# A change to a kernel

A Trainium2 kernel in raw Bass for eight cores. Each change is traced through the code before it is run; then its result is given, and at the end why.

## The inputs

From the reference program:

~~~python
D_MODEL = 2048
BATCH = 1
SEQ = 512
DEPTH = 2
N_A_LAYERS = DEPTH // 2
N_B_LAYERS = DEPTH - N_A_LAYERS
EPS = 1e-6
ROPE_THETA = 500000.0
Q_BLOCK = 128
NEG = -1e30
MLA_HEADS = 16
MLA_Q_LORA = 512
MLA_KV_LORA = 512
MLA_NOPE = 128
MLA_ROPE = 64
MLA_QK = MLA_NOPE + MLA_ROPE
MLA_V = 128
MLA_WIDTH = MLA_HEADS * MLA_V
MLA_IN = MLA_Q_LORA + MLA_KV_LORA + MLA_ROPE + MLA_WIDTH
SWA_HEADS = 32
SWA_KV_HEADS = 8
SWA_GROUP = SWA_HEADS // SWA_KV_HEADS
SWA_HEAD_DIM = 64
SWA_ROPE = SWA_HEAD_DIM // 4
SWA_WINDOW = 128
SWA_WIDTH = SWA_HEADS * SWA_HEAD_DIM
SWA_KV_WIDTH = SWA_KV_HEADS * SWA_HEAD_DIM
SWA_IN = 2 * SWA_WIDTH
kernel_name = 'yoco_mla_swa_sink_hybrid'
_drawn_inputs = setup_inputs
def setup_inputs(seed: int = 0) -> dict:
    key = jax.random.key(seed)
    ks = jax.random.split(key, 24)
    f32 = jnp.float32
    def w(k, shape, fan_in):
        return jax.random.normal(k, shape, f32) * (fan_in ** -0.5)
    def gain(k, shape):
        return 1.0 + 0.02 * jax.random.normal(k, shape, f32)
    nA, nB = N_A_LAYERS, N_B_LAYERS
    x = jax.random.normal(ks[0], (BATCH, SEQ, D_MODEL), f32)
    offsets = jax.random.randint(ks[1], (BATCH, 1), 0, 4096, dtype=jnp.int32)
    positions = offsets + jnp.arange(SEQ, dtype=jnp.int32)[None, :]
    return {
        'x': x,
        'positions': positions,
        'a_norm': gain(ks[2], (nA, D_MODEL)),
        'a_w_in': w(ks[3], (nA, D_MODEL, MLA_IN), D_MODEL),
        'a_q_latent_norm': gain(ks[4], (nA, MLA_Q_LORA)),
        'a_w_q_up': w(ks[5], (nA, MLA_Q_LORA, MLA_HEADS * MLA_QK), MLA_Q_LORA),
        'a_kv_latent_norm': gain(ks[6], (nA, MLA_KV_LORA)),
        'a_w_kv_up': w(ks[7], (nA, MLA_KV_LORA, MLA_HEADS * (MLA_NOPE + MLA_V)), MLA_KV_LORA),
        'a_q_head_norm': gain(ks[8], (nA, MLA_QK)),
        'a_k_head_norm': gain(ks[9], (nA, MLA_QK)),
        'a_w_o': w(ks[10], (nA, MLA_WIDTH, D_MODEL), MLA_WIDTH),
        'kv_norm': gain(ks[11], (D_MODEL,)),
        'kv_w': w(ks[12], (D_MODEL, 2 * SWA_KV_WIDTH), D_MODEL),
        'kv_k_head_norm': gain(ks[13], (SWA_HEAD_DIM,)),
        'b_norm': gain(ks[14], (nB, D_MODEL)),
        'b_w_in': w(ks[15], (nB, D_MODEL, SWA_IN), D_MODEL),
        'b_q_head_norm': gain(ks[16], (nB, SWA_HEAD_DIM)),
        'b_sinks': 0.5 * jax.random.normal(ks[17], (nB, SWA_HEADS), f32),
        'b_w_o': w(ks[18], (nB, SWA_WIDTH, D_MODEL), SWA_WIDTH),
    }
def setup_inputs(seed=0):
    import zlib
    import numpy as np
    out = dict(_drawn_inputs(seed))
    spreads = {}
    factors = {'a_norm': 8.0,
     'a_q_latent_norm': 8.0,
     'a_kv_latent_norm': 8.0,
     'a_q_head_norm': 8.0,
     'a_k_head_norm': 8.0,
     'kv_norm': 8.0,
     'kv_k_head_norm': 8.0,
     'b_norm': 8.0,
     'b_q_head_norm': 8.0,
     'b_sinks': 196.972}
    for name, (base, spread) in spreads.items():
        noise = np.random.default_rng([zlib.crc32(name.encode()), seed]).standard_normal(out[name].shape)
        drawn = base * np.exp(spread * noise) if base else spread * noise
        out[name] = __import__('jax').numpy.asarray(drawn.astype(out[name].dtype))
    for name, factor in factors.items():
        out[name] = (out[name] * factor).astype(out[name].dtype)
    return out
~~~

## The kernel

This version passes the check below. Parts that the changes do not touch are left out, as marked.

~~~python
from contextlib import ExitStack
import concourse.bass as bass
from concourse import mybir
import numpy as np
ALU = mybir.AluOpType
ACT = mybir.ActivationFunctionType
F32 = mybir.dt.float32
F32R = mybir.dt.float32r
BF16 = mybir.dt.bfloat16
I32 = mybir.dt.int32
AX_X = mybir.AxisListType.X
N_CORES = 8
P = 128
S = 512
D = 2048
KD = D // P
OWN = S // N_CORES
BAND = 128
WIN = OWN + BAND
HT = WIN // 2
# ... lines 21 to 25 left out
A_HEADS = 16
LORA = 512
KL = LORA // P
NOPE = 128
# ... lines 30 to 35 left out
A_GRP = 4
GROUPS_A = A_HEADS // A_GRP
TT = S // P
# ... lines 39 to 44 left out
PAIRS_B = B_HEADS // 2
QW = B_HEADS * HD
KW = B_KV * HD
NB = D // S
KVW_UNITS = 16
POOL_EVERY = 4
UW = 1024
G_RING = 3
Q_RING = 4
RING_A = 6
LAST_A = 2 * RING_A
RING_B = 10
RING = RING_B + LAST_A
AHEAD = 3
ARENA = 207 * 1024
C_IDENT, C_PERM, C_ONES, C_COS, C_SIN, C_STACK, C_INV, C_HEAD, C_PAIR, C_END = (
    0, 128, 256, 384, 512, 640, 704, 706, 850, 994)
G_A, G_KV, G_B, G_QA, G_KVA, G_QN, G_KN, G_QR, G_KR, G_SINK, G_BK, G_BQ, G_END = (
    0, 16, 32, 48, 52, 56, 57, 58, 59, 60, 76, 140, 204)
TAB = S + WIN
TAB_PARTS = 4
FREQS = ROPE // 2
# ... lines 67 to 73 stand in the diff
def head_of(i):
    return i - i // 3 - 1
def queries_after(j):
    u = j - 3 - (j > 9)
# ... lines 78 to 80 left out
def two_pi_parts():
    parts, rest = [], TWO_PI
    for _ in range(3):
        q = 2.0 ** (np.floor(np.log2(rest)) - 7)
        parts.append(float(np.floor(rest / q) * q))
        rest -= parts[-1]
    return parts + [float(np.float32(rest))]
class Plan:
    def __init__(self):
# ... lines 90 to 103 stand in the diff
            if queries_after(j):
                add("qup", 1)
        for g in range(GROUPS_A):
            add("kup", 2)
# ... lines 108 to 114 stand in the diff
            count += 1
            self.used.append(count)
        count = len(self.src)
        self.slot = [r % RING_A for r in range(count)]
        self.before = [r - RING_A if r >= RING_A else None for r in range(count)]
        self.loads = [16 * (r // RING_A + 1) for r in range(count)]
        self.plain, self.place = [], {}
        for i in range(KVW_UNITS):
            self.plain += [("kvw", i), ("bin", i)]
        self.plain += [("bin", i) for i in range(KVW_UNITS, 16 * NB)]
        self.plain += [("wob", i) for i in range(8 * NB)]
        for u, source in enumerate(self.plain):
# ... lines 127 to 138 stand in the diff
    plan = Plan()
    with ExitStack() as ctx:
        base = (nc.sbuf_base + 31) // 32 * 32
        ctx.enter_context(nc.sbuf_tensor("arena", [P, ARENA // 4], F32))
        def place(offset, *buffers):
            made = []
            for name, shape, dt in buffers:
                width = int(np.prod(shape[1:])) * (2 if dt == BF16 else 4)
                made.append(nc.alloc_sbuf_tensor_at(name, shape, dt, offset=base + offset))
                offset += (width + 31) // 32 * 32
            assert offset <= ARENA - 64, (buffers[-1][0], offset)
            return *made, offset
        (cst, ident_bf, mask_a, mask_b, gains, qgain, nsink, rq, qsum, mx, nmx, minus_half, mean_q, mean_k, ss_w, ss_k, factor,
         kr_mean, k_ss, k_mean, rk, den, rden, r1, cos_k, nsin_k,
         ssk, rkb, ssq, rqb, nmxb, denb, eskb, rdenb, high_a, raw_a, at_x) = place(
# ... lines 154 to 157 left out
            ("mean_q", [P, 2], F32), ("mean_k", [P, TT], F32), ("ss_w", [P, 2, 2], F32), ("ss_k", [P, TT, 2], F32), ("factor", [P, 4, TT], F32), ("kr_mean", [P, TT], F32),
# ... lines 159 to 162 left out
            ("high_a", [P, RING_A, UW], F32R), ("raw_a", [P, RING_A, UW], F32))
        low_a, _ = place(at_x - 4 * RING_A * UW, ("low_a", [P, RING_A, UW], F32R))
        ident, perm, ones = (cst[:, c:c + P] for c in (C_IDENT, C_PERM, C_ONES))
        stack = cst[:, C_STACK:C_INV]
        xk_hi, xk_lo, at_x1 = place(at_x, ("xk_hi", [P, KD, S], F32R), ("xk_lo", [P, KD, S], F32R))
        xk_raw, _ = place(at_x + 4 * KD * S, ("xk_raw", [P, KD, S], F32))
        qn, at_b, = place(at_x, ("qn", [P, A_HEADS, 2 * WIN], F32R))
        c_hi, c_lo, qr, v_tok, prob_t, end = place(
            at_b, ("c_hi", [P, KL, S], F32R), ("c_lo", [P, KL, S], F32R), ("qr", [P, A_HEADS, WIN], F32R),
            ("v_tok", [P, S // P, A_GRP * VD], F32), ("prob_t", [P, 4 * WIN], F32))
        assert end <= at_x1
        at_v = end - 4 * 4 * WIN - 4 * 4 * S
        raw_b, end = place(at_b, ("raw_b", [P, RING_B, UW], F32))
        assert end <= at_x1
        raw_c, _ = place(at_x - 8 * RING_A * UW, ("raw_c", [P, LAST_A, UW], F32))
        xq, at_t = place(at_x1, ("xq", [P, 2, KD, WIN], F32R))
        xq_raw, _ = place(at_x1 + 4 * KD * WIN, ("xq_raw", [P, KD, WIN], F32))
        kr_raw, kr0, krg, kr_t1, end = place(
            at_v, *((n, [P, S], F32) for n in ("kr_raw", "kr0", "krg", "kr_t1")))
        assert end <= at_x1
        k_hi, k_lo, k_tok, prob, end = place(
            at_x1, ("k_hi", [P, 2, S], F32R), ("k_lo", [P, 2, S], F32R), ("k_tok", [P, TT, A_GRP * NOPE], F32),
            ("prob", [P, 2, 2, S], F32))
        assert end <= at_t
        xkv, end = place(at_x1, ("xkv", [P, KD, WIN], F32))
        gate, cq_raw, at_th, = place(at_t, ("gate", [P, KD, WIN], F32), ("cq_raw", [P, KL, WIN], F32))
        sq_c, ckv, end = place(at_t, ("sq_c", [P, 2, S], F32), ("ckv", [P, KL, S], F32))
        assert end <= at_t + 4 * KD * WIN
        cq_sq, _ = place(at_th, ("cq_sq", [P, KL, WIN], F32))
# ... lines 192 to 201 stand in the diff
            ("rot", [P, 2, WIN], F32))
        k_sq, kr_h, kr_l, end = place(
            at_s + 4 * S, ("k_sq", [P, S], F32), ("kr_h", [P, 2, S], F32R), ("kr_l", [P, 2, S], F32R))
        pos_i, pos_f, angle, turn, red, fix, sines, cosines, end2 = place(
# ... lines 206 to 211 stand in the diff
            ("acc_own", [P, 2 * OWN], F32), ("kb_h", [P, B_KV, WIN], F32R), ("kb_l", [P, B_KV, WIN], F32R),
            ("kv_half", [P, KW], F32))
        v_b, kt, kt_sq, k_dup, kp, end = place(
            at_x, ("v_b", [P, 2, KW], F32), ("kt", [P, 2, KW], F32), ("kt_sq", [P, 2, KW], F32),
            ("k_dup", [P, 2, B_KV, 2, HD], F32), ("kp", [P, 4 * B_HEADS * BH], F32))
        assert end <= at_b
        pt_b, end = place(at_x + 4 * 2 * KW, ("pt_b", [P, PAIRS_B, 2, P], F32))
        assert end <= at_b
        qt, tmp_q, q_sq_b, q_st, end = place(
            at_t, ("qt", [P, QW], F32), ("tmp_q", [P, 2, S], F32), ("q_sq_b", [P, S], F32),
            ("q_st", [P, PAIRS_B, 2, OWN], F32R))
        assert end <= at_t + 2 * 4 * KD * WIN
        og_b, _ = place(at_t, ("og_b", [P, KD, OWN], F32))
        y, _ = place(at_t + 4 * (QW + 2 * S + S), ("y", [P, NB, S], F32))
        p_b, g_tmp, th_b, h_b, end = place(
            at_x1, ("p_b", [P, PAIRS_B, WIN], F32), ("g_tmp", [P, G_RING, S], F32), ("th_b", [P, S], F32),
            ("h_b", [P, S], F32))
        assert end <= at_t
        bank = [ctx.enter_context(nc.psum_tensor(f"bank{n}", [P, S], F32)) for n in range(8)]
        def sem(name):
            return ctx.enter_context(nc.semaphore(name))
        ld = [sem(f"ld{n}") for n in range(RING_A)]
        ld_b = [sem(f"ld_b{n}") for n in range(RING)]
        s_used_b = sem("s_used_b")
        s_pos, s_cst, s_gains, s_masks, s_store = (sem(n) for n in (
            "s_pos", "s_cst", "s_gains", "s_masks", "s_store"))
# ... lines 238 to 244 stand in the diff
            "s_sum", "s_mean", "s_pow", "s_diag", "s_spread", "s_rq"))
        s_cqsq, s_cqn, s_cqh, s_cql = (sem(n) for n in ("s_cqsq", "s_cqn", "s_cqh", "s_cql"))
        s_sqc, s_cn, s_ch, s_cl = (sem(n) for n in ("s_sqc", "s_cn", "s_ch", "s_cl"))
        s_gm, s_th, s_gate = sem("s_gm"), sem("s_th"), sem("s_gate")
        s_red, s_sin, s_spr, s_tab, s_tabt, s_tabs = (sem(n) for n in (
            "s_red", "s_sin", "s_spr", "s_tab", "s_tabt", "s_tabs"))
        s_krg, s_krp, s_krrot, s_krt, s_krtok, s_krsq, s_krsum = (sem(n) for n in (
            "s_krg", "s_krp", "s_krrot", "s_krt", "s_krtok", "s_krsq", "s_krsum"))
        s_qsq, s_qg, s_qp, s_rot, s_qrh, s_qrl, s_qh, s_ql, s_qs, s_qsc, s_rqt, s_rqm, s_rqn = (sem(n) for n in (
            "s_qsq", "s_qg", "s_qp", "s_rot", "s_qrh", "s_qrl", "s_qh", "s_ql", "s_qs", "s_qsc", "s_rqt", "s_rqm", "s_rqn"))
        s_k, s_kc, s_kss, s_kmean, s_rk, s_ksc, s_ktr, s_kh, s_kd = (sem(n) for n in (
            "s_k", "s_kc", "s_kss", "s_kmean", "s_rk", "s_ksc", "s_ktr", "s_kh", "s_kd"))
        s_sc, s_max, s_exp, s_rden, s_pn = (sem(n) for n in ("s_sc", "s_max", "s_exp", "s_rden", "s_pn"))
        s_pt, s_pt_a, s_pt_d, s_pv, s_of, s_ogh, s_ogl = (sem(n) for n in (
            "s_pt", "s_pt_a", "s_pt_d", "s_pv", "s_of", "s_ogh", "s_ogl"))
        s_v, s_va, s_vd = sem("s_v"), sem("s_va"), sem("s_vd")
        s_x1sq, s_x1h, s_acc1, s_accd, s_x1t, s_x1tok, s_sum1, s_mean1, s_r1 = (sem(n) for n in (
            "s_x1sq", "s_x1h", "s_acc1", "s_accd", "s_x1t", "s_x1tok", "s_sum1", "s_mean1", "s_r1"))
        s_kvh, s_kt, s_vb, s_ktsq, s_ssk, s_rkb, s_kro, s_kdup, s_kbt, s_kbh, s_kbl = (sem(n) for n in (
            "s_kvh", "s_kt", "s_vb", "s_ktsq", "s_ssk", "s_rkb", "s_kro", "s_kdup", "s_kbt", "s_kbh", "s_kbl"))
        s_qsb, s_ssq, s_rqb, s_qro, s_qt, s_qsth, s_qstl = (sem(n) for n in ("s_qsb", "s_ssq", "s_rqb", "s_qro", "s_qt", "s_qsth", "s_qstl"))
        s_sb, s_nmxb, s_expb, s_pb, s_ptb, s_ptb_e, s_pvb = (sem(n) for n in (
            "s_sb", "s_nmxb", "s_expb", "s_pb", "s_ptb", "s_ptb_e", "s_pvb"))
        s_gt, s_thb, s_ogb, s_y = (sem(n) for n in ("s_gt", "s_thb", "s_ogb", "s_y"))
        block = ctx.enter_context(nc.Block())
        N_CKV, N_KR, N_CQ = 0, KL, KL + 1
        N_PH = N_CQ + KL
        gates_at, queries_at = [], []
        for j in range(KD):
            gates_at.append(N_PH + len(gates_at) + len(queries_at))
            for i in queries_after(j):
                queries_at.append(N_PH + len(gates_at) + len(queries_at))
# ... lines 277 to 279 left out
        def low_part(r):
            return (s_lo_pool if plan.pool_low[r] else s_lo), plan.low[r]
# ... lines 282 to 293 left out
        def raw(r, n):
            return raw_a[:, plan.slot[r], 0:n]
        def high(r):
            return high_a[:, plan.slot[r], :]
        def low(r):
# ... lines 299 to 301 left out
        def plain(u):
# ... lines 303 to 305 left out
            slot = plan.slot[last_a(n - RING_B)]
# ... lines 307 to 309 left out
        def unit(name, i):
            return plan.start[name][i]
        def used(r):
            return plan.used[plan.w_of[r]]
        def out_count(n):
            if n <= N_KR:
                return used(unit("ckv", 2 * (n - N_CKV) + 1))
            if n < N_PH:
                return used(unit("cq", 2 * (n - N_CQ) + 1))
            if n in gates_at:
                return used(unit("gate", 2 * gates_at.index(n) + 1))
            if n in queries_at:
                i = queries_at.index(n)
                r = unit("qup", i // 2)
                return plan.half[plan.w_of[r]] if i % 2 == 0 else used(r)
            if n < N_BIN:
                return used(unit("wo", 2 * (n - N_WO) + 1))
# ... lines 327 to 331 left out
        def tile_ready(engine, name, signal, g, t):
            if t < TT - 1:
                engine.wait_ge(signal, (TT - 1) * g + t + 1)
            else:
                engine.wait_ge(s_used, used(unit(name, 2 * g + 1)))
        def split_end(name, i):
            return min(unit(name, i) + 1 + AHEAD, len(plan.src))
        def end_cq(j):
            return split_end("cq", 2 * j + 1)
        def end_gate(j):
            return split_end("gate", 2 * j + 1)
        def end_ckv(j):
            return split_end("ckv", 2 * j + 1)
        def end_qup(i):
            return split_end("qup", i // 2)
        def end_head(h):
            return unit("kup", 0) + 6 + h
# ... lines 349 to 351 left out
        def _(sp):
            sp.dma_start(gains[:, :], io["gains"]).then_inc(s_gains, 16)
            def residual(m):
                sp.wait_ge(s_of, 4 * m + 4)
                sp.dma_start(x_res[:, 4 * m:4 * m + 4, :], io["x_res"][:, 4 * m:4 * m + 4, :]).then_inc(s_res[m], 16)
            def load_plain(u):
                if u >= RING:
                    sp.wait_ge(s_used_b, u - RING + 1)
                elif u >= RING_B:
                    sp.wait_ge(s_used, used(last_a(u - RING_B)))
                elif u == 0:
                    sp.wait_ge(s_used, used(unit("vup", 2 * GROUPS_A - 1)))
                elif u == 4:
                    sp.wait_ge(s_sc, 2 * A_HEADS)
                elif u == 7:
# ... lines 367 to 391 stand in the diff
                    for u in range(4):
                        load_plain(u)
                if name == "wo" and RING_A <= i < 2 * RING_A:
# ... lines 395 to 397 left out
            for u in range(RING_B, len(plan.plain)):
                load_plain(u)
            for g in range(NB):
                sp.wait_ge(s_y, g + 1)
                sp.dma_start(io["out"][:, g * S:(g + 1) * S], y[0:OWN, g, :]).then_inc(s_store, 16)
            sp.wait_ge(s_store, 16 * NB)
        @block.gpsimd
        def _(pool):
            chain = [0]
            def link(ins):
                chain[0] += 1
                ins.then_inc(s_chain_p, 1)
                pool.wait_ge(s_chain_p, chain[0])
            link(nc.gpsimd.memset(minus_half[:, :], -0.5))
            def inverse_root(dst, src, n):
                return nc.gpsimd.tensor_tensor(dst, src, minus_half[0:src.shape[0], 0:n], ALU.pow)
            def factors(n, rows, tiles):
                pool.wait_ge(s_mean, n + 1)
                inverse_root(factor[0:rows, n, 0:tiles], factor[0:rows, n, 0:tiles], tiles).then_inc(s_pow, 1)
            def whole_turns(quarter):
                link(nc.gpsimd.tensor_scalar(turn[:, :], angle[:, :], 1.0 / TWO_PI, quarter, ALU.mult, ALU.add))
                link(nc.gpsimd.tensor_scalar(turn[:, :], turn[:, :], MAGIC, MAGIC, ALU.add, ALU.subtract))
                src = angle
                for piece in two_pi_parts():
                    link(nc.gpsimd.tensor_scalar(fix[:, :], turn[:, :], -piece, 1.0, ALU.mult, ALU.mult))
                    link(nc.gpsimd.tensor_tensor(red[:, :], fix[:, :], src[:, :], ALU.add))
                    src = red
# ... lines 425 to 442 left out
            factors(F_X, HT, 2)
            factors(F_Q, HT, 2)
            done = [0]
            def splits(end):
                while done[0] < end:
                    r = done[0]
                    if plan.pool_low[r]:
                        pool.wait_ge(s_hi, r + 1)
                        nc.gpsimd.tensor_tensor(low(r), raw(r, UW), high(r).bitcast(F32),
                                                ALU.subtract).then_inc(s_lo_pool, 1)
                    done[0] += 1
# ... lines 454 to 457 left out
            def scaled_keys(h):
# ... lines 459 to 464 left out
                at = h % A_GRP * NOPE
                by = rk[:, g % 2, :, h % A_GRP].unsqueeze(2).to_broadcast([P, TT, P])
                nc.gpsimd.tensor_tensor(k_tok[:, :, at:at + NOPE], k_tok[:, :, at:at + NOPE], by, ALU.mult)
                nc.gpsimd.tensor_tensor(kr_s[:, h % 2, :, :], kr_tok[:, :, :], by, ALU.mult).then_inc(s_ksc, 1)
            pool.wait_ge(s_rqm, 1)
            v = rq[0:HT, :, :].rearrange("p t h -> p (t h)")
# ... lines 471 to 474 left out
            for h in range(A_HEADS):
                if h + 2 < A_HEADS:
                    scaled_keys(h + 2)
                for t in range(2):
                    pool.wait_ge(s_rden, 2 * h + t + 1)
                    v = prob[0:HT, h % 2, t, :]
                    c = 2 * (h % 2) + t
                    nc.gpsimd.tensor_scalar(v, v, rden[0:HT, c:c + 1], 1.0, ALU.mult, ALU.mult).then_inc(s_pn, 1)
            for j in range(KD):
                splits(end_wo(j))
# ... lines 485 to 503 left out
        def _(act):
            def copy(dst, src, scale=None):
                if scale is None:
                    return nc.scalar.activation(dst, src, ACT.Copy)
                return nc.scalar.activation(dst, src, ACT.Copy, scale=scale)
            def square(dst, src):
                return nc.scalar.activation(dst, src, ACT.Square)
            done = [0]
# ... lines 512 to 528 stand in the diff
                out_ready(n)
                if n >= 3:
                    act.wait_ge(s_pd, n - 2)
                copy(tmp[:, n % 3, :], out_bank(n)[:, WIN:2 * WIN]).then_inc(s_pa, 1)
            act.wait_ge(s_gains, 16)
            copy(qgain[:, 1:2], gains[:, G_QR:G_QR + 1], A_SCALE)
            def key_input_high(n):
                act.wait_ge(ld_b[n], 16)
# ... lines 537 to 539 left out
            def query_input_high(n):
                act.wait_ge(ld_b[XK_UNITS + n], 16)
# ... lines 542 to 544 left out
            for i in range(2):
                splits(i + 1)
                for n in range(XK_UNITS // 2 * i, XK_UNITS // 2 * (i + 1)):
                    key_input_high(n)
            for j in range(KL):
                splits(end_ckv(j))
                out_ready(N_CKV + j)
# ... lines 552 to 561 stand in the diff
                    copy(mask_a[:, :, :], masks_f[:, 0:2 * S].rearrange("p (t s) -> p t s", t=2))
                    copy(mask_b[:, :], masks_f[:, 2 * S:2 * S + WIN])
# ... lines 564 to 569 stand in the diff
                    nc.scalar.activation(v[:, :], v[:, :], ACT.Sin).then_inc(s_sin, 1)
            def tables_out():
                act.wait_ge(s_spr, 2 * TAB_PARTS)
                for q in range(TAB_PARTS):
                    copy(sin_t[:, q * TW:(q + 1) * TW], bank[4 + q][:, 0:TW])
                    copy(cos_t[:, q * TW:(q + 1) * TW], bank[4 + q][:, TW:2 * TW]).then_inc(s_tab, 1)
# ... lines 576 to 580 left out
            def latents_high(j):
                act.wait_ge(s_cn, j + 1)
                copy(c_hi[:, j, :], ckv[:, j, :]).then_inc(s_ch, 1)
# ... lines 584 to 587 left out
            def queries_gained(i):
                act.wait_ge(s_pd, queries_at[i] + 1)
                p, h = pair_of(i), head_of(i)
                if p is not None:
# ... lines 592 to 599 left out
            def latent_query_squares(j):
                act.wait_ge(s_pd, N_CQ + j + 1)
                square(cq_sq[:, j, :], cq_raw[:, j, :]).then_inc(s_cqsq, 1)
# ... lines 603 to 608 stand in the diff
                else:
                    latent_query_squares(j - 1)
                if j == 1:
                    table_sines()
                if j == 3:
                    latent_query_squares(j)
                    for k in range(KL):
# ... lines 616 to 618 left out
            for j in range(KD):
                splits(end_gate(j))
                second_half(gates_at[j])
                if j == 2:
                    act.wait_ge(s_cqn, 1)
                    copy(cq[:, :, 0:WIN], cq_raw[:, :, :]).then_inc(s_cqh, 1)
                if j == 9:
                    gate_tanh(0)
                for i in queries_after(j):
                    splits(end_qup(i))
# ... lines 629 to 656 left out
            splits(end_head(-1) - 1)
            act.wait_ge(s_cl, KL)
# ... lines 659 to 664 left out
            def probs(h):
                for t in range(2):
# ... lines 667 to 670 left out
                    nc.scalar.activation(prob[0:HT, h % 2, t, :], bank[2 + t][0:HT, :], ACT.Exp,
                                         bias=nmx[0:HT, c:c + 1], scale=rq[0:HT, t, h:h + 1],
                                         accum_out=den[0:HT, c:c + 1]).then_inc(s_exp, 1)
# ... lines 674 to 678 left out
            def gated_high(h):
                act.wait_ge(s_of, h + 1)
                copy(qn[:, h, 0:WIN], of[:, h % 2, :]).then_inc(s_ogh, 1)
# ... lines 682 to 758 left out
            def stack_high(b):
                act.wait_ge(s_qt, b + 1)
                src = bank[4 + 2 * b][:, :].rearrange("p (h s) -> p h s", s=OWN)
                copy(q_st[0:HD, 8 * b:8 * b + 8, 0, :], src[0:HD])
                copy(q_st[HD:P, 8 * b:8 * b + 8, 1, :], src[HD:P]).then_inc(s_qsth, 1)
# ... lines 764 to 827 left out
        def _(dve):
            chain = [0]
            def link(ins):
                chain[0] += 1
                ins.then_inc(s_chain_d, 1)
                dve.wait_ge(s_chain_d, chain[0])
            def rest(dst, src, high, scale=None):
                if scale is None:
                    return nc.vector.tensor_tensor(dst, src, high.bitcast(F32), ALU.subtract)
                return nc.vector.scalar_tensor_tensor(out=dst, in0=src, scalar=scale, in1=high.bitcast(F32),
                                                      op0=ALU.mult, op1=ALU.subtract)
            def spread(n, rows, tiles):
# ... lines 840 to 842 left out
                for t in range(tiles):
                    ins = nc.vector.tensor_scalar(diag[0:rows, t, 0:rows], ident[0:rows, 0:rows],
                                                  factor[0:rows, n, t:t + 1], None, ALU.mult)
                ins.then_inc(s_diag, 1)
# ... lines 847 to 853 stand in the diff
            def splits(end):
                while done[0] < end:
                    split(done[0])
                    done[0] += 1
            def join(n, dst):
                dve.wait_ge(s_pa, pa_count(n))
                return nc.vector.tensor_tensor(dst, out_bank(n)[:, 0:WIN], tmp[:, n % 3, :], ALU.add)
            def pa_count(n):
                if n < N_WO:
                    return n + 1 - KL
                return n + 1 - KL - KD
# ... lines 865 to 876 left out
            def query_input_low(n):
                dve.wait_ge(s_xh, XK_UNITS + n + 1)
                for k in range(XQ_CH * n, XQ_CH * n + XQ_CH):
                    ins = rest(xq[:, 1, k, :], xq_raw[:, k, :], xq[:, 0, k, :], gains[:, G_A + k:G_A + k + 1])
                ins.then_inc(s_xl, 1)
            for i in range(2):
                splits(i + 1)
# ... lines 884 to 890 stand in the diff
                link(nc.vector.tensor_scalar(mean_q[0:HT, :], mean_q[0:HT, :], EPS, None, ALU.mult))
            def query_mean():
                dve.wait_ge(s_sum, KL + 1)
# ... lines 894 to 900 stand in the diff
                link(nc.vector.tensor_scalar(mean_k[:, :], mean_k[:, :], EPS, None, ALU.mult))
            def queries_scaled():
                dve.wait_ge(s_spread, F_Q + 1)
                for k in range(KL):
# ... lines 905 to 908 left out
            def latents_out(j):
                dve.wait_ge(s_sqc, j + 1)
                nc.vector.tensor_copy(ckv[:, j, :], bank[(N_CKV + j) % 2][:, :]).then_inc(s_pd, 1)
            def latents_mean():
                dve.wait_ge(s_sum, KL)
                nc.vector.scalar_tensor_tensor(out=factor[:, F_C, :], in0=bank[5][:, 0:TT], scalar=1.0 / LORA,
# ... lines 915 to 924 stand in the diff
            splits(end_ckv(3))
            spread(F_K, P, TT)
            latents_out(3)
            splits(end_ckv(KL))
# ... lines 929 to 932 left out
            def latents_normalized(j):
                if j == 0:
                    dve.wait_ge(s_spread, F_C + 1)
                nc.vector.scalar_tensor_tensor(out=ckv[:, j, :], in0=ckv[:, j, :],
                                               scalar=gains[:, G_KVA + j:G_KVA + j + 1], in1=bank[2][:, :],
                                               op0=ALU.mult, op1=ALU.mult).then_inc(s_cn, 1)
            def rotary_keys():
                dve.wait_ge(s_krg, 1)
                dve.wait_ge(s_tab, TAB_PARTS)
                nc.vector.tensor_tensor(kr_t1[:, :], krg[:, :], cos_t[:, 0:S], ALU.mult)
                dve.wait_ge(s_krp, 1)
                link(nc.vector.tensor_tensor(kr_raw[:, :], bank[7][:, :], sin_t[:, 0:S], ALU.mult))
# ... lines 945 to 949 left out
            def rotate(p):
# ... lines 951 to 955 left out
                nc.vector.tensor_tensor(rt1[:, :], q_g[:, p % Q_RING, :], cos_t[:, S:TAB], ALU.mult)
                dve.wait_ge(s_qp, p + 1)
                link(nc.vector.tensor_tensor(rt2[:, :], bank[4 + p % 2][:, 0:WIN], sin_t[:, S:TAB], ALU.mult))
# ... lines 959 to 964 left out
            def queries_joined(i):
                if i >= Q_RING:
                    dve.wait_ge(s_qsq, i + 1 - Q_RING)
                    if pair_of(i - Q_RING) is not None:
# ... lines 969 to 972 left out
            def gate_scaled(b):
                dve.wait_ge(s_pd, gates_at[8 * b + 7] + 1)
                v = gate[:, 8 * b:8 * b + 8, :]
                nc.vector.tensor_tensor(v, v, r_q[:, :].unsqueeze(1).to_broadcast([P, 8, WIN]),
# ... lines 977 to 982 left out
            def latents_low(k):
                dve.wait_ge(s_ch, k + 1)
                rest(c_lo[:, k, :], ckv[:, k, :], c_hi[:, k, :]).then_inc(s_cl, 1)
# ... lines 986 to 997 left out
            for j in range(KD):
# ... lines 999 to 1003 left out
                if j == 5:
                    dve.wait_ge(s_cl, KL)
# ... lines 1006 to 1011 left out
                if j == 1:
                    dve.wait_ge(s_spread, F_X + 1)
                    nc.vector.tensor_copy(r_q[:, :], bank[2][:, 0:WIN]).then_inc(s_rq, 1)
                if j == 2:
                    dve.wait_ge(s_cqh, 1)
                    rest(cq[:, :, WIN:2 * WIN], cq_raw[:, :, :], cq[:, :, 0:WIN]).then_inc(s_cql, 1)
# ... lines 1018 to 1076 left out
            def reciprocals(h):
                for t in range(2):
                    c = 2 * (h % 2) + t
                    dve.wait_ge(s_exp, 2 * h + t + 1)
                    nc.vector.reciprocal(rden[0:HT, c:c + 1], den[0:HT, c:c + 1]).then_inc(s_rden, 1)
# ... lines 1082 to 1093 left out
            def gated_low(h):
                dve.wait_ge(s_ogh, h + 1)
                rest(qn[:, h, WIN:2 * WIN], of[:, h % 2, :], qn[:, h, 0:WIN]).then_inc(s_ogl, 1)
# ... lines 1097 to 1120 left out
            for j in range(KD):
# ... lines 1122 to 1125 left out
                dve.wait_ge(s_used, out_count(n))
# ... lines 1127 to 1205 left out
            def stack_low(b):
                dve.wait_ge(s_qsth, b + 1)
                src = bank[4 + 2 * b][:, :].rearrange("p (h s) -> p h s", s=OWN)
                heads = slice(8 * b, 8 * b + 8)
                rest(q_st[HD:P, heads, 0, :], src[0:HD], q_st[0:HD, heads, 0, :])
                rest(q_st[0:HD, heads, 1, :], src[HD:P], q_st[HD:P, heads, 1, :]).then_inc(s_qstl, 1)
# ... lines 1212 to 1283 left out
            for g in range(NB):
# ... lines 1285 to 1288 left out
                dve.wait_ge(s_pa, n + 1 - KL - KD)
# ... lines 1290 to 1293 left out
        def _(pe):
# ... lines 1295 to 1297 left out
            def bank_free(n):
# ... lines 1299 to 1311 left out
                elif n >= 2:
                    if n - 2 >= N_BIN + NB:
                        pe.wait_ge(s_pa, n - 1 - KL - KD)
                    if not N_BIN + NB <= n - 2 < N_WOB:
                        pe.wait_ge(s_pd, pd_count(n - 2))
            def window_chunk(n, tiles, acts, before=lambda k: None):
                dst = out_bank(n)
                bank_free(n)
                for k, (r, at) in enumerate(tiles):
# ... lines 1321 to 1337 left out
                    if last or tiles[k + 1][0] != r:
                        ins.then_inc(s_used, 1)
# ... lines 1340 to 1357 left out
            def spread_tables():
                pe.wait_ge(s_sin, 2)
                for n, (v, at) in enumerate(((sines, C_SIN), (cosines, C_COS))):
                    for q in range(TAB_PARTS):
                        rows = slice(q * FREQS, (q + 1) * FREQS)
# ... lines 1363 to 1374 left out
            for j in range(KL + 1):
                n = N_CKV + j
                bank_free(n)
                for k in range(KD):
# ... lines 1379 to 1386 left out
                    if k % 8 == 7:
                        mm.then_inc(s_used, 1)
# ... lines 1389 to 1393 left out
            pe.wait_ge(s_xl, XK_UNITS + XQ_UNITS)
# ... lines 1395 to 1402 left out
            def query_sums(i):
                pe.wait_ge(s_qsq, i + 1)
                if pair_of(i) is not None:
                    at = C_PAIR + A_HEADS - 2 * pair_of(i)
                else:
                    at = C_HEAD + A_HEADS - head_of(i)
# ... lines 1409 to 1439 left out
            for j in range(KD):
                window_chunk(gates_at[j], rows_of("gate", j), inputs)
                if j == 0:
                    pe.wait_ge(s_cqsq, KL)
                    token_sums(bank[3], [cq_sq[:, c, :] for c in range(KL)], HT)
                    pe.wait_ge(s_cn, KL)
# ... lines 1446 to 1454 left out
            def tokens_group(name, signal, g, free, dst):
                rs = [unit(name, 2 * g + i) for i in range(2)]
                slots = [weights(r) for r in rs]
                for t in range(TT):
                    free(t)
                    for k in range(KL):
# ... lines 1461 to 1463 left out
                        if t == TT - 1 and k % 2:
                            mm.then_inc(s_used, 1)
# ... lines 1466 to 1491 left out
            def key_transposes(h):
# ... lines 1493 to 1497 left out
                at = h % A_GRP * NOPE
# ... lines 1499 to 1515 left out
            def transposed_probs(h):
                pe.wait_ge(s_pn, 2 * h + 2)
                for b in range(2):
                    if h:
                        pe.wait_ge(s_pt_d if b else s_pt_a, h)
                    for k in range(2):
                        for t in range(2):
                            at = k * WIN + t * HT
# ... lines 1524 to 1539 left out
            pe.wait_ge(s_cl, KL)
# ... lines 1541 to 1570 left out
            for table, dst in ((cos_t, bank[6]), (sin_t, bank[7])):
                for t, at in enumerate((0, WIN - P)):
                    mm = nc.tensor.transpose(dst[:, t * P:(t + 1) * P], table[:, S + at:S + at + P], ident)
# ... lines 1574 to 1587 left out
            def stream_sums():
                pe.wait_ge(s_accd, 1)
                pe.wait_ge(s_tabs, 1)
                nc.tensor.matmul(bank[6][:, 0:1], acc_1[:, 0:BAND], ones[:, 0:1], start=True, stop=True)
                nc.tensor.matmul(bank[6][:, 1:2], acc_own[:, :], ones[:, 0:1], start=True,
# ... lines 1593 to 1599 stand in the diff
                w = landed("kvw", i)
                if i == 8:
                    pe.wait_ge(s_x1tok, KD // 4)
                halo, own = bank[2 + 2 * (i // 8)], bank[3 + 2 * (i // 8)]
# ... lines 1604 to 1638 left out
            def transposed_b(m):
# ... lines 1640 to 1647 left out
                for a in range(2):
                    for c in range(2):
                        at = a * 2 * P + c * P
                        mm = nc.tensor.transpose(probs_bank(m)[:, at:at + P],
# ... lines 1652 to 1663 left out
            def gate_columns(g):
                pe.wait_ge(s_pa, N_BIN + NB + g + 1 - KL - KD)
                pe.wait_ge(s_ptb_e, 7 + g // 2)
                for f in range(4):
                    at = (4 * g + f) % 8 * OWN
# ... lines 1669 to 1671 left out
            def keys_transposed(b):
# ... lines 1673 to 1677 left out
                for g in range(2):
                    for t in range(2):
                        at, n = g * WIN + t * BAND, OWN if t else BAND
# ... lines 1681 to 1784 left out
def build(nc):
    io = {n: nc.dram_tensor(f"in_{n}", s, I32 if n == "pos" else F32, kind="ExternalInput").ap()
          for n, s in _SHAPES.items()}
    io["out"] = nc.dram_tensor("out", (OWN, D), F32, kind="ExternalOutput").ap()
    trunk(nc, io)
def kernel(x, positions, a_norm, a_w_in, a_q_latent_norm, a_w_q_up, a_kv_latent_norm, a_w_kv_up,
# ... lines 1791 to 1804 left out
    def rows(v):
# ... lines 1806 to 1836 left out
~~~

## The check

Each version is built for the chip and then run in the instruction-level simulator with its race detector on. The run must end, and the outputs must be finite and agree with the reference within bounds. A version can fail by a data race, a semaphore race, a deadlock, NaN or inf, wrong values, a read of memory that it has not written, or a refusal by the build. The simulator fills memory that was never written with NaN and refuses most reads of bytes that still belong to an earlier tile.

## Change 1, to the kernel above

~~~diff
--- before.py
+++ after.py
@@ -67,7 +67,9 @@
 TW = TAB // TAB_PARTS
 XQ_UNITS, XQ_CH = 4, 4
 XK_UNITS, XK_CH = 8, 2
-INPUTS = ("xw", "xs")
+SQ_RING = 3
+SQUARES = [("xs", i) for i in range(2 * TT)] + [("xw", i) for i in range(4)]
+SQUARES_AFTER = {3: 3, 5: 1, 6: 1, 7: 1, 8: 1, 9: 1, 10: 1, 11: 1, 12: 1, 13: 1}
 F_K, F_C, F_X, F_Q = 0, 1, 2, 3
 def pair_of(i):
     return i // 3 if i % 3 == 0 else None
@@ -90,14 +92,7 @@
         self.src, self.start = [], {}
         self.w_of, self.used, self.half = [], [], {}
         add = self.add
-        add("ckv", 3)
-        for i in range(TT):
-            add("xs", 2)
-            add("ckv", 1)
-        for i in range(2):
-            add("xw", 2)
-            add("ckv", 1)
-        add("ckv", 1)
+        add("ckv", 2 * KL + 2)
         add("cq", 2 * KL)
         for j in range(KD):
             add("gate", 2)
@@ -108,7 +103,7 @@
             add("vup", 2)
         add("wo", 2 * KD)
         count = 0
-        for w, (name, _) in enumerate(s for s in self.src if s[0] not in INPUTS):
+        for w, (name, _) in enumerate(self.src):
             if name == "qup":
                 count += 1
                 self.half[w] = count
@@ -127,12 +122,11 @@
             self.place[source] = u
         self.pool_low = [r >= self.start["wo"][0] + 2 * POOL_EVERY and r % POOL_EVERY == 0
                          for r in range(len(self.src))]
-        self.low = [sum(self.pool_low[r] == self.pool_low[q] and self.src[q][0] not in ("xw", "xs")
-                        for q in range(r + 1)) for r in range(len(self.src))]
+        self.low = [sum(self.pool_low[r] == self.pool_low[q] for q in range(r + 1)) for r in range(len(self.src))]
     def add(self, name, count):
         index = self.start.setdefault(name, [])
         for _ in range(count):
-            self.w_of.append(None if name in INPUTS else sum(w is not None for w in self.w_of))
+            self.w_of.append(len(self.w_of))
             index.append(len(self.src))
             self.src.append((name, len(index) - 1))
 def trunk(nc, io):
@@ -192,10 +186,11 @@
         th, end = place(at_th, ("th", [P, KD // 2, WIN], F32))
         kr_s, end2 = place(at_th, ("kr_s", [P, 2, TT, P], F32))
         assert end2 <= end
-        (tmp, r_q, diag, cos_t, sin_t, cq, of, at_s) = place(
+        (tmp, r_q, diag, cos_t, sin_t, at_cq) = place(
             end + 12 * S, ("tmp", [P, 3, WIN], F32), ("r_q", [P, WIN], F32),
             ("diag", [P, TT, P], F32), ("cos_t", [P, TAB], F32),
-            ("sin_t", [P, TAB], F32), ("cq", [P, KL, 2 * WIN], F32R), ("of", [P, 2, WIN], F32))
+            ("sin_t", [P, TAB], F32))
+        cq, of, at_s = place(at_cq, ("cq", [P, KL, 2 * WIN], F32R), ("of", [P, 2, WIN], F32))
         kr_tok, kr_sq, q_raw, q_sq, q_g, rt1, rt2, rot, end = place(
             at_s, ("kr_tok", [P, TT, P], F32), ("kr_sq", [P, S], F32), ("q_raw", [P, Q_RING, WIN], F32),
             ("q_sq", [P, Q_RING, WIN], F32), ("q_g", [P, Q_RING, WIN], F32), ("rt1", [P, WIN], F32), ("rt2", [P, WIN], F32),
@@ -206,6 +201,8 @@
             at_s, ("pos_i", [P, TW], I32), *((n, [P, TW], F32) for n in (
                 "pos_f", "angle", "turn", "red", "fix", "sines", "cosines")))
         masks_f, end2 = place(end2, ("masks_f", [P, 2 * S + WIN], F32))
+        sq_raw = [place(at, (f"sq_raw{n}", [P, UW], F32))[0]
+                  for n, at in enumerate((at_th + 4 * KL * WIN, at_th + 4 * KL * WIN + 4 * UW, at_cq))]
         x_res, x1, x1_tok, xb, x1_sq, acc_1, acc_own, kb_h, kb_l, kv_half, end = place(
             at_t, ("x_res", [P, KD, WIN], F32), ("x1", [P, KD, WIN], F32), ("x1_tok", [P, D], F32),
             ("xb", [P, KD, OWN], F32), ("x1_sq", [P, 2, WIN], F32), ("acc_1", [P, WIN], F32),
@@ -238,7 +235,7 @@
         s_res = [sem(f"s_res{n}") for n in range(4)]
         s_hi, s_lo, s_lo_pool, s_used = sem("s_hi"), sem("s_lo"), sem("s_lo_pool"), sem("s_used")
         s_pa, s_pd = sem("s_pa"), sem("s_pd")
-        s_chain_d, s_chain_p, s_chain_a = sem("s_chain_d"), sem("s_chain_p"), sem("s_chain_a")
+        s_chain_d, s_chain_p, s_xsq = sem("s_chain_d"), sem("s_chain_p"), sem("s_xsq")
         s_gain = sem("s_gain")
         s_xh, s_xl = sem("s_xh"), sem("s_xl")
         s_sum, s_mean, s_pow, s_diag, s_spread, s_rq = (sem(n) for n in (
@@ -367,25 +364,33 @@
                     sp.wait_ge(s_pv, A_HEADS)
                 name, i = plan.plain[u]
                 sp.dma_start(plain(u), io[name][i]).then_inc(ld_b[u % RING], 16)
+            squares = [0]
+            def load_squares():
+                q = squares[0]
+                squares[0] += 1
+                name, i = SQUARES[q]
+                if q >= SQ_RING:
+                    sp.wait_ge(s_xsq, q - SQ_RING + 1)
+                sp.dma_start(sq_raw[q % SQ_RING][0:HT if name == "xw" else P, :], io[name][i]
+                             ).then_inc(ld_b[XK_UNITS + XQ_UNITS + q % SQ_RING], 16)
             for r, (name, i) in enumerate(plan.src):
                 before = plan.before[r]
                 if before is not None:
-                    kind, n = plan.src[before]
-                    if kind in INPUTS:
-                        sp.wait_ge(s_hi, before + 1)
-                    else:
-                        sp.wait_ge(s_used, used(before))
-                sp.dma_start(raw(r, UW)[0:HT if name == "xw" else P, :], io[name][i]).then_inc(ld[plan.slot[r]], 16)
+                    sp.wait_ge(s_used, used(before))
+                sp.dma_start(raw(r, UW), io[name][i]).then_inc(ld[plan.slot[r]], 16)
                 if name == "ckv" and i < 2:
                     for n in range(XK_UNITS // 2 * i, XK_UNITS // 2 * (i + 1)):
                         sp.dma_start(xk_raw[:, XK_CH * n:XK_CH * n + XK_CH, :], io["xk"][n]).then_inc(ld_b[n], 16)
-                if (name, i) == ("ckv", 3):
+                if (name, i) == ("ckv", 2):
                     sp.dma_start(cst[:, :], io["consts"]).then_inc(s_cst, 16)
                     sp.dma_start(pos_i[:, :], io["pos"]).then_inc(s_pos, 16)
                     sp.dma_start(masks_f[:, :], io["masks"]).then_inc(s_masks, 16)
+                if (name, i) == ("ckv", 4):
                     for n in range(XQ_UNITS):
                         sp.dma_start(xq_raw[:, XQ_CH * n:XQ_CH * n + XQ_CH, :], io["xq"][n]
                                      ).then_inc(ld_b[XK_UNITS + n], 16)
+                for _ in range(SQUARES_AFTER.get(r, 0)):
+                    load_squares()
                 if (name, i) == ("wo", RING_A - 1):
                     for m in range(3):
                         residual(m)
@@ -512,17 +517,22 @@
             def split(r):
                 name, i = plan.src[r]
                 act.wait_ge(ld[plan.slot[r]], plan.loads[r])
-                if name in ("xw", "xs"):
-                    rows, sums = (HT, ss_w) if name == "xw" else (P, ss_k)
-                    v = raw(r, UW)[0:rows, :]
-                    nc.scalar.activation(v, v, ACT.Square,
-                                         accum_out=sums[0:rows, i // 2, i % 2:i % 2 + 1]).then_inc(s_hi, 1)
-                else:
-                    copy(high(r), raw(r, UW)).then_inc(s_hi, 1)
+                copy(high(r), raw(r, UW)).then_inc(s_hi, 1)
             def splits(end):
                 while done[0] < end:
                     split(done[0])
                     done[0] += 1
+            squared = [0]
+            def input_squares(end):
+                while squared[0] < end:
+                    q = squared[0]
+                    squared[0] += 1
+                    act.wait_ge(ld_b[XK_UNITS + XQ_UNITS + q % SQ_RING], 16 * (q // SQ_RING + 1))
+                    name, i = SQUARES[q]
+                    rows, sums = (HT, ss_w) if name == "xw" else (P, ss_k)
+                    v = sq_raw[q % SQ_RING][0:rows, :]
+                    nc.scalar.activation(v, v, ACT.Square,
+                                         accum_out=sums[0:rows, i // 2, i % 2:i % 2 + 1]).then_inc(s_xsq, 1)
             def out_ready(n):
                 act.wait_ge(s_used, out_count(n))
             def second_half(n):
@@ -552,10 +562,11 @@
                 if j >= 2:
                     act.wait_ge(s_sum, j - 1)
                 square(sq_c[:, j % 2, :], bank[(N_CKV + j) % 2][:, :]).then_inc(s_sqc, 1)
-                if j == 0:
+                input_squares((3, 5, 8, 8)[j])
+                if j == 1:
                     for n in range(XQ_UNITS):
                         query_input_high(n)
-                if j == 1:
+                if j == 0:
                     act.wait_ge(s_cst, 16)
                     act.wait_ge(s_masks, 16)
                     copy(ident_bf[:, :], ident)
@@ -564,6 +575,7 @@
             splits(end_ckv(KL))
             out_ready(N_KR)
             copy(kr_raw[:, :], bank[N_KR % 2][:, :]).then_inc(s_pa, 1)
+            input_squares(9)
             def table_sines():
                 for n, v in enumerate((sines, cosines)):
                     act.wait_ge(s_red, n + 1)
@@ -603,6 +615,7 @@
             for j in range(KL):
                 splits(end_cq(j))
                 second_half(N_CQ + j)
+                input_squares((11, 12, 12, 12)[j])
                 if j == 0:
                     act.wait_ge(s_pd, N_KR + 1)
                     copy(krg[:, :], kr0[:, :], gains[:, G_KR:G_KR + 1]).then_inc(s_krg, 1)
@@ -847,7 +860,7 @@
             done = [0]
             def split(r):
                 name, i = plan.src[r]
-                if plan.pool_low[r] or name in INPUTS:
+                if plan.pool_low[r]:
                     return
                 dve.wait_ge(s_hi, r + 1)
                 rest(low(r), raw(r, UW), high(r)).then_inc(s_lo, 1)
@@ -884,7 +897,7 @@
                 for n in range(XK_UNITS // 2 * i, XK_UNITS // 2 * (i + 1)):
                     key_input_low(n)
             def input_mean():
-                dve.wait_ge(s_hi, unit("xw", 3) + 1)
+                dve.wait_ge(s_xsq, len(SQUARES))
                 link(nc.vector.tensor_tensor(mean_q[0:HT, :], ss_w[0:HT, :, 0], ss_w[0:HT, :, 1], ALU.add))
                 link(nc.vector.tensor_scalar(mean_q[0:HT, :], mean_q[0:HT, :], 1.0 / D, EPS, ALU.mult, ALU.add))
                 nc.vector.tensor_copy(factor[0:HT, F_X, 0:2], mean_q[0:HT, :]).then_inc(s_mean, 1)
@@ -894,7 +907,7 @@
                 nc.vector.scalar_tensor_tensor(out=factor[0:HT, F_Q, 0:2], in0=bank[3][0:HT, 0:2], scalar=1.0 / LORA,
                                                in1=mean_q[0:HT, :], op0=ALU.mult, op1=ALU.add).then_inc(s_mean, 1)
             def key_mean():
-                dve.wait_ge(s_hi, unit("xs", 2 * TT - 1) + 1)
+                dve.wait_ge(s_xsq, 2 * TT)
                 link(nc.vector.tensor_tensor(mean_k[:, :], ss_k[:, :, 0], ss_k[:, :, 1], ALU.add))
                 link(nc.vector.tensor_scalar(mean_k[:, :], mean_k[:, :], 1.0 / D, EPS, ALU.mult, ALU.add))
                 nc.vector.tensor_copy(factor[:, F_K, :], mean_k[:, :]).then_inc(s_mean, 1)
@@ -915,10 +928,10 @@
                                                in1=mean_k[:, :], op0=ALU.mult, op1=ALU.add).then_inc(s_mean, 1)
             splits(end_ckv(0))
             latents_out(0)
+            splits(end_ckv(1))
+            latents_out(1)
             for n in range(XQ_UNITS):
                 query_input_low(n)
-            splits(end_ckv(1))
-            latents_out(1)
             splits(end_ckv(2))
             latents_out(2)
             key_mean()
@@ -1593,7 +1606,8 @@
                                  stop=True).then_inc(s_sum1, 1)
             def landed(name, i):
                 u = plan.place[name, i]
-                first = u % RING < XK_UNITS + XQ_UNITS
+                n = u % RING - XK_UNITS - XQ_UNITS
+                first = 1 if n < 0 else len(SQUARES) // SQ_RING if n < SQ_RING else 0
                 pe.wait_ge(ld_b[u % RING], 16 * (u // RING + 1 + first))
                 return plain(u)
             def kv_unit(i):
~~~

### Trace

1. Hunks in order.
 - Constants: `INPUTS` goes; `SQ_RING = 3`, `SQUARES` (8 xs + 4 xw) and `SQUARES_AFTER` arrive.
 - Plan: the 12 input units leave the weight ring; `w_of`, `used` and `low` lose their filters.
 - Layout: `cq`, `of` move to a second `place` call; `sq_raw[0..2]` are aliases.
 - Semaphores: `s_chain_a` becomes `s_xsq`.
 - SP: `load_squares` on `ld_b[12..14]`; cst, pos and masks load after ckv 2, xq after ckv 4.
 - ACT: `input_squares`; the mask copies and xq highs swap j.
 - DVE: no `INPUTS` test, means wait on `s_xsq`, xq lows follow `latents_out(1)`.
 - PE: `landed` gets a new base.

2. Plan counts. `add("ckv", 2 * KL + 2)` gives r=0..9 and cq gives r=10..17. Every unit is a weight, so `w_of[r]=r`. Every ACT split increments `s_hi`, so `dve.wait_ge(s_hi, r + 1)` matches. Every non-pool unit increments `s_lo`, so `low` matches. Removing 12 units shifts r by 12, a multiple of both RING_A=6 and POOL_EVERY=4: later slots and the pool choice of wo units are unchanged. Closed.

3. Bytes from at_t, with WIN=192. gate is 0..12288, cq_raw 12288..15360, at_th=15360, and cq_sq 15360..18432. sq_raw0 starts at at_th+3072: 18432..22528. sq_raw1 is 22528..26624. `th` ends at 21504, and tmp starts at 21504+6144=27648. So both fit below tmp. sq_c and ckv are 0..12288, disjoint. sq_raw2 takes 4096 of cq's 6144 bytes. No arena growth.

4. Who else touches those bytes early? `th` is first written by `gate_tanh(0)` at gate j==9, and kr_s, x1 and x_res belong to later phases. cq is written by ACT at gate j==2 after `act.wait_ge(s_cqn, 1)`. DVE produces `s_cqn` behind the F_Q spread, whose mean uses `mean_q`, made after `dve.wait_ge(s_xsq, len(SQUARES))`. All twelve squares therefore precede the cq write. Closed by that chain.

5. Ring semaphores. Loads: q=0,1,2 at r=3; q=3..11 at r=5..13; total 3+9=12. q=3 waits `s_xsq` 1, q=7 waits 5, q=11 waits 9, each freeing its slot. ACT waits `ld_b[12+q%3]` at 16*(q//3+1): q=0 at 16, q=7 at 48, q=11 at 64. One DMA per slot is in flight, so the full count means that load, as the Trainium skill on DMA completion counts requires. RING=22, so indices 12..14 exist.

6. `landed`: u%RING=12 gives n=0 and first=12//3=4; u=12 waits 16*(0+1+4)=80, which is 64 from squares plus 16. u%22=11 keeps first=1; u%22=15 gives 0. Correct.

7. First trips for deadlock. SP issues r=0..3, q0..2, r=4, xq, r=5, then waits `s_xsq` 1. ACT at j=0 does splits up to `end_ckv(0)`=5, waits for two used weights, squares, then does `input_squares(3)`. All of that is loaded. cst and masks were issued after ckv 2, so their waits close. SP then issues q3, r=6, q4, r=7, q5.

8. Middle trips. At j=1 splits reach 7 and `input_squares(5)` needs q3 and q4, issued. xq was issued after ckv 4, so the highs close; DVE does the lows after `latents_out(1)`, and r<7 is already split. SP's q6 and q7 wait 4 and 5, satisfied at j=1. At j=2 `input_squares(8)` needs q5..q7, with r=8 and r=9 waiting on used(2) and used(3) from PE j=1. DVE's `key_mean` waits 8 after `latents_out(2)`, which itself waits for ACT's third square; ACT reaches count 8 right after. At j=3 splits reach 11, with r=10 behind used(4). After it, splits(13) needs r=12 behind used(6), which PE j=3 supplies.

9. Last trips. `input_squares(9)` needs q8 (at r=10, wait 6, met). cq j=0: splits(15), output N_CQ from r=10,11, then squares to 11, needing q9 and q10 with waits 7 and 8. q11 sits after r=13 and waits 9, met before the cq loop. cq j=1: splits(17), needing r=15,16 behind used(9), used(10), then `second_half`, then square q11, reaching 12.

10. Does the late count 12 block DVE? `second_half(N_CQ+1)` needs r=12,13, and the low of r=13 comes from DVE splits beyond `end_ckv(KL)`=13. If `input_mean()` were called before the DVE cq splits pass r=13, DVE would wait for 12 while ACT waits for PE and PE for DVE: a cycle. The call stands in left-out lines (929-932 or 986-997). The printed consumer, `dve.wait_ge(s_spread, F_X + 1)`, is at gate j==1. `latents_normalized` reads the F_C spread in bank[2], where r_q later reads F_X, so the F_X spread belongs late. No printed line puts the call early. This stays an open risk, not a finding.

11. Data of the sums. Each square writes its own `sums[..., i // 2, i % 2]`, and xw uses HT=96 rows in load, square and sum. At count 8 exactly the eight xs units are finished, so `key_mean` reads complete ss_k while ACT writes only ss_w. In-place ACT squares in SBUF are legal, and SP refills a slot only after `s_xsq`. The values match the old code.

12. Removed name and moved reads. No printed line uses `s_chain_a`. ACT's `ident_bf` and mask copies follow their own load waits. xq_raw is the second half of xq; high then low keep the `s_xh` and `s_xl` counts, and PE's full `s_xl` wait precedes the xq matmuls.

13. Weighing. Memory, counts and the ckv-phase schedule close. The only ranked fault is the possible cycle through the left-out `input_mean` call. The riskiest new access is sq_raw2 over cq, closed by `act.wait_ge(s_cqn, 1)` behind the `s_xsq` 12 wait. The forecast is a pass, with a hang as the alternative.

Verdict before the run: it passes the check (chance of passing: 72 in 100).

### Result

The version passed the check. It also gave the right result on a Trainium2 chip.

## Why change 1 passed

A near version deadlocked:

~~~text
DeadlockException: Deadlock detected!
simulate(): machine quiescent with 26 timeline(s) still parked — deadlock:
  Core 0: ACT waits for SP, SP waits for ACT.
  Core 0: ACT is stuck at I-1048 (Activation, kernel.py:512): ld2 (Sem102) is 32 and must be >= 48. SP I-234 (DMACopy, kernel.py:380) would add 16, but comes 1 instruction after I-232, where SP is stuck; 15 more instructions would add to it.
  Core 0: SP is stuck at I-232 (DMACopy, 
~~~

From that version to this one:

~~~diff
--- before.py
+++ after.py
@@ -576,4 +576,5 @@
             out_ready(N_KR)
             copy(kr_raw[:, :], bank[N_KR % 2][:, :]).then_inc(s_pa, 1)
+            input_squares(9)
             def table_sines():
                 for n, v in enumerate((sines, cosines)):
@@ -615,5 +616,5 @@
                 splits(end_cq(j))
                 second_half(N_CQ + j)
-                input_squares((10, 12, 12, 12)[j])
+                input_squares((11, 12, 12, 12)[j])
                 if j == 0:
                     act.wait_ge(s_pd, N_KR + 1)
~~~

The tightest place is the first cq trip on ACT. `splits(end_cq(j))` with j=0 covers r up to 14, and r=14 waits on slot 2 for 16 * (14 // 6 + 1) = 48. SP reaches that load only after the square load placed after r=13. That load is q=11, which first does `sp.wait_ge(s_xsq, q - SQ_RING + 1)`, a wait for 9. The ckv loop ends at `input_squares(8)`, so the ninth square must come before `splits(15)`. The added `input_squares(9)` after the `kr_raw` copy supplies it. Its own data, q=8, is issued after r=10 and waits only for 6, so ACT can always finish it.

Without that line `s_xsq` stays at 8 when ACT enters the cq loop. SP parks on q=11 and ACT parks on r=14. The message matches: `ld2` is 32 and must be >= 48, and the SP copy that would add 16 comes after the instruction where SP is stuck. The text is cut before it names SP's semaphore, but its first line says that SP waits for ACT. Among the printed SP waits between the loads of r=8 and r=14, only those on `s_xsq` are met by ACT, since the others are on `s_used`, which PE raises. The last of them before r=14 is the wait of q=11 for 9. The other changed line, 10 to 11, stands after `splits(15)` in the cq trip, so it cannot free this wait. The deciding rule comes from the code: each engine runs its waits in program order, and these two waits each need what stands behind the other.

The trace in hindsight. The forecast was right. Step 9 decided it: "q11 sits after r=13 and waits 9, met before the cq loop" is exactly what the near version lacked, though step 13 ranked the `cq` alias as the riskiest access instead. Recounted: `end_cq(0)` is 15, square loads total 12, `landed` waits 80 at u=12, and sq_raw0 and sq_raw1 span 18432 to 26624 below `tmp` at 27648. Step 10 rested on left-out lines, the place of the `input_mean()` call; the pass settles that no cycle forms there.

To carry over. When loads from a second ring are interleaved into one in-order DMA issuing queue, check at each consumer wait that every ring-reuse wait ahead of the needed load is met by work that does not need what stands behind the consumer's wait, above all where the consumer prefetches several units ahead.
